# A change to a kernel

A Trainium2 kernel in raw Bass. Each change is traced through the code before it is run; then its result is given, and at the end why.

## The inputs

From the reference program:

~~~python
D_MODEL = 1024
BATCH = 1
SEQ = 512
DEPTH = 2
DEC_BATCH = 8
DEC_SEQ = 1
PAST_LEN = 4096
PAGE_SIZE = 128
N_EVEN = (DEPTH + 1) // 2
N_ODD = DEPTH // 2
CHUNK = 64
CONV_W = 4
EPS = 1e-6
DN_HEADS = 4
DN_DK = 128
DN_DV = 128
DN_QK = DN_HEADS * DN_DK
DN_V = DN_HEADS * DN_DV
DN_CONV_DIM = 2 * DN_QK + DN_V
SSM_HEADS = 8
SSM_P = 64
SSM_INNER = SSM_HEADS * SSM_P
SSM_GROUPS = 2
SSM_N = 128
SSM_CONV_DIM = SSM_INNER + 2 * SSM_GROUPS * SSM_N
MIX_EVEN = DN_V + SSM_INNER
IN_EVEN = DN_CONV_DIM + 2 * DN_HEADS + DN_V + SSM_INNER + SSM_CONV_DIM + SSM_HEADS
GLA_HEADS = 4
GLA_DK = 128
GLA_DV = 256
GLA_K = GLA_HEADS * GLA_DK
GLA_V = GLA_HEADS * GLA_DV
GLA_LR = 16
GLA_NORMALIZER = 16.0
IN_ODD = 2 * GLA_K + 2 * GLA_V + GLA_LR
PEER_HEADS = 8
PEER_DQ = 256
PEER_NKEYS = 128
PEER_TOPK = 16
PEER_N = PEER_NKEYS * PEER_NKEYS
PEER_BLOCK = 256
kernel_name = "hybrid_gdn_ssd_gla_peer_step"
~~~

The reference program's inputs, by name, type and shape:

~~~text
x_prompt: float32 [1, 512, 1024]
x_sample: float32 [8, 1, 1024]
state_dn_conv: float32 [1, 8, 3, 1536]
state_dn: float32 [1, 8, 4, 128, 128]
state_ssm_conv: float32 [1, 8, 3, 1024]
state_ssm: float32 [1, 8, 8, 64, 128]
state_gla: float32 [1, 8, 4, 128, 256]
ln_mix: float32 [2, 1024]
ln_ffn: float32 [2, 1024]
ln_final: float32 [1024]
w_in_even: float32 [1, 1024, 3600]
w_out_even: float32 [1, 1024, 1024]
dn_conv_w: float32 [1, 4, 1536]
dn_a_log: float32 [1, 4]
dn_dt_bias: float32 [1, 4]
dn_norm_w: float32 [1, 128]
ssm_conv_w: float32 [1, 4, 1024]
ssm_conv_b: float32 [1, 1024]
ssm_a_log: float32 [1, 8]
ssm_dt_bias: float32 [1, 8]
ssm_d: float32 [1, 8]
ssm_norm_w: float32 [1, 512]
w_in_odd: float32 [1, 1024, 3088]
gla_w_gate2: float32 [1, 16, 512]
gla_b_gate: float32 [1, 512]
gla_norm_w: float32 [1, 256]
w_out_odd: float32 [1, 1024, 1024]
peer_w_q: float32 [2, 1024, 2048]
peer_keys1: float32 [2, 8, 128, 128]
peer_keys2: float32 [2, 8, 128, 128]
peer_u: float32 [2, 16384, 1024]
peer_v: float32 [2, 16384, 1024]
~~~

## The kernel

This version passes the check below. Parts that the changes do not touch are left out, as marked.

~~~python
import concourse.bass as bass
from concourse import mybir
from contextlib import ExitStack
P = 128
D = 1024
KD = D // P
NP_TOK = 512
NS_TOK = 8
T = 520
EPS = 1e-6
NKEY = 128
TOPK = 16
PH = 8
# ... lines 14 to 27 left out
GEMMS = [("even_in", 28), ("even_out", 8), ("query0", 16), ("odd_in", 24), ("odd_out", 8), ("query1", 16)]
BLOCKS = dict(GEMMS)
BASE = {name: sum(b for _, b in GEMMS[:k]) for k, (name, _) in enumerate(GEMMS)}
NBLOCKS = sum(BLOCKS.values())
S = 4
PAIR_AT = (0, 256)
PAIR_N = (256, 264)
MAXN = 264
TILE_AT = (0, 128, 256, 384, 512)
ROWS = (P, P, P, P, NS_TOK)
ORDER = [(name, p) for names in (("even_in", "even_out", "query0"), ("odd_in", "odd_out", "query1"))
         for p in range(2) for name in names]
FIRST_BLOCK = {k: sum(BLOCKS[n] for n, _ in ORDER[:i]) for i, k in enumerate(ORDER)}
# ... lines 41 to 49 left out
TURNED = [g - n for g, n in enumerate(SUMMED)]
# ... lines 51 to 54 left out
GROUP = 2
def score_no(u, h=PH - 1):
    return h + 1 if u == 0 else PH + u
END = 1 << 30
# ... lines 59 to 66 stand in the diff
    return min(ODD_B + off, FIRST[7] - 1) if p else min(ODD_A + off, FIRST[5] - 1)
def topk_slot(u, off):
    at, _, limit = TOPK_AT[u]
    return -1 if u == 0 else min(at + off, limit)
def step_off(u, i):
# ... lines 72 to 83 stand in the diff
        self.slot = next(work, END)
    def upto(self, now):
        while self.slot <= now:
            self.slot = next(self.work, END)
def build_program(nc, io):
# ... lines 89 to 92 left out
    with ExitStack() as ctx:
        def sb(name, shape, dt=f32):
            return ctx.enter_context(nc.sbuf_tensor(name, shape, dt))
        sems = {}
        def sem(name):
            if name not in sems:
                sems[name] = ctx.enter_context(nc.semaphore(name))
            return sems[name]
        xT = sb("xT", [P, KD, T])
        wring = sb("wring", [P, WSLOTS, KD, P])
        masks = sb("masks", [P, NMASK, P])
# ... lines 104 to 110 stand in the diff
        glr_w = sb("glr_w", [P, KD, 16])
        small_b = sb("small_b", [P, 16])
        a_log = sb("a_log", [P, 12])
        head_w = sb("head_w", [P, 16])
        gate2 = sb("gate2", [17, 512])
        pack = sb("pack", [P, 144])
        ps = ctx.enter_context(nc.psum_tensor("ps", [P, 8, 512], f32))
        ident = masks[:, IDENT, :]
        ones = masks[:, ONES, :]
# ... lines 120 to 136 left out
        hT = sb("hT", [P, KD, MAXN])
# ... lines 138 to 141 left out
        KEEP = 8912
        keep = sb("keep", [P, KEEP])
        SCRATCH = 11400
        scratch = sb("scratch", [P, SCRATCH])
        class Region:
            def __init__(self, of, size, at=0):
                self.of, self.at, self.end = of, at, size
            def take(self, *shape, dt=f32):
                n = 1
                for x in shape:
                    n *= x
                v = self.of[:, self.at:self.at + n]
                self.at += n
                assert self.at <= self.end, (self.at, self.end)
                if dt != f32:
                    v = v.bitcast(dt)
                if len(shape) == 2:
                    v = v.rearrange("p (a b) -> p a b", a=shape[0])
                if len(shape) == 3:
                    v = v.rearrange("p (a b c) -> p a b c", a=shape[0], b=shape[1])
                return v
        ev = Region(keep, KEEP)
        conv = ev.take(20, MAXN)
        gz = ev.take(8, MAXN)
        hist = ev.take(20, 3)
        tail_c = ev.take(3, 20)
        g_raw = ev.take(5, 16)
        g_abs = ev.take(5, 16)
        g_sp = ev.take(5, 16)
        g12 = ev.take(5, 12)
        beta = ev.take(5, 4)
        neg_a = ev.take(12)
        norm_at = ev.at
# ... lines 175 to 180 stand in the diff
        temps = (scan_temps(Region(scratch, SCRATCH)),
                 scan_temps(Region(ring[:, :, :].rearrange("p r d -> p (r d)"), RING * 2 * D)))
        SCAN_BANKS = ((0, 1, 2, 3, 7), (4, 5, 6, 7, 3), (2, 3, 4, 5, 6))
        cv = Region(scratch, SCRATCH)
        buf_c = cv.take(3, 20, NS_TOK)
# ... lines 186 to 191 stand in the diff
        sm_ssm = sm.take(NS_TOK, 512)
        sm_r = sm.take(4, NS_TOK)
# ... lines 194 to 197 left out
        od = Region(keep, KEEP)
        oproj = od.take(24, MAXN)
# ... lines 200 to 205 left out
        nrt = nm.take(MAXN)
        ok = Region(scratch, SCRATCH)
# ... lines 208 to 211 left out
        sm_a2 = ok.take(4, NS_TOK)
        sm_q = ok.take(4, NS_TOK)
# ... lines 214 to 220 stand in the diff
        keys = tk.take(2 * PH, NKEY)
        score = tk.take(2 * PH, NKEY)
        eq = score.rearrange("p a b -> p (a b)").rearrange("p (h c) -> p h c", h=PH)
        cand_at = tk.at
        cand = tk.take(PH, TOPK * TOPK)
        late = Region(scratch, tk.at, cand_at)
# ... lines 227 to 275 left out
        def side_by_side(scan):
            first, second = Strand(scan(0)), Strand(scan(1))
# ... lines 278 to 299 left out
                        sp.wait_ge(sem("gemm_done"), b - WSLOTS + 1)
# ... lines 301 to 303 left out
        def _(pool):
            LAG = RING
            def even(p):
                def at(off):
                    return even_slot(p, off + LAG)
                if p:
                    yield at(E_IN + done_off("even_in", 19))
                    pool.wait_ge(sem("chosen"), 2)
# ... lines 312 to 314 left out
                    pool.dma_start(io["o_conv_s"], new_c).then_inc(sem("conv_stored"), 16)
                    pool.dma_start(io["o_conv_p"], tail_c).then_inc(sem("conv_stored"), 16)
# ... lines 317 to 345 left out
            def odd(p):
                def at(off):
# ... lines 348 to 383 left out
            for u, (L, t) in enumerate(UNITS):
                if t == S:
                    pool.wait_ge(sem("tail_chosen"), L + 1)
                elif u:
                    pool.wait_ge(sem("chosen"), u + 1)
# ... lines 389 to 402 left out
            pool.wait_ge(sem("conv_stored"), 32)
# ... lines 404 to 409 left out
        def _(pe):
            def mm(out, lhsT, rhs, start=True, stop=True):
                return pe.matmul(out, lhsT, rhs, start=start, stop=stop)
            def norm(k, p):
# ... lines 414 to 416 left out
                mm(ps[:, 2, 0:n], ones, nacc[:, 0:n]).then_inc(sem("ssq_ready"), 1)
            def first_scores(h):
                pe.wait_ge(sem("keys_loaded"), 16)
                pe.wait_ge(sem("gemm_free"), FIRST_BLOCK["query0", 0] + 2 * h + 2)
                if h >= 4:
                    pe.wait_ge(sem("score_ready"), score_no(0, h - 4))
# ... lines 423 to 428 stand in the diff
                pe.wait_ge(sem("h_ready") if norm is not None else sem("mix_ready"),
                           norm_no(norm, p) + 1 if norm is not None else 2 * (name == "odd_out") + p + 1)
                for j in range(BLOCKS[name]):
                    b = FIRST_BLOCK[name, p] + j
                    for c in range(KD):
                        if (KD * j + c) % RATE[name] == 0:
                            yield slot(p, off + (KD * j + c) // RATE[name])
                        if c == 0:
                            pe.wait_ge(sem(f"w_loaded{b % WSLOTS}"), 16 * (b // WSLOTS + 1))
                            if b >= 2:
# ... lines 439 to 444 stand in the diff
                        if j == BLOCKS[name] - 1:
                            first_scores(j // 2)
            def scan_even(n):
                slot = even_scan(n)
                q, m = n % 2, n // 2
                A, B, C, E, G = SCAN_BANKS[min(n, 2)]
                (dec, erow, nmat, qkt, kbt, kout, vb, pmat, xmat, vt, qi, xd, xo, nl, btk, eend, gct, egc, b_e, d_end) = temps[n == 1]
                kb, wt, vn = vt, vt, xmat
                at = 128 * (n % 2)
                def col(b):
                    return conv[:, b, at:at + P]
                yield slot(0)
# ... lines 457 to 463 stand in the diff
                    mm(ps[:, A + h // 4, (h % 4) * P:(h % 4 + 1) * P], g12[:, n, h:h + 1].to_broadcast([P, P]), causal)
                yield slot(3)
                mm(ps[:, G, 0:12], causal, g12[:, n, :])
                yield slot(4)
                for h in range(4):
                    last = mm(ps[:, E, h * P:(h + 1) * P], beta[:, n, h:h + 1].to_broadcast([P, P]), ident)
# ... lines 470 to 558 left out
            def sample_even():
# ... lines 560 to 600 left out
                for k in range(4):
                    yield slot(29 + k // 2)
                    for b in range(NS_TOK):
                        last = mm(ps[:, 5, 32 + k * 8 + b:32 + k * 8 + b + 1], sm_ssm[:, b, k * P:(k + 1) * P],
                                  conv[:, 18 + k // 2, c0 + b:c0 + b + 1])
                last.then_inc(sem("sm_y_mm"), 1)
            def even(p):
                n = PAIR_N[p]
# ... lines 609 to 651 stand in the diff
            def scan_odd(n):
                slot = odd_scan(n)
                i, at = n % 2, 128 * (n % 2)
# ... lines 655 to 660 left out
                pe.wait_ge(sem("gemm_free"), FIRST_BLOCK["odd_in", n // 2] + BLOCKS["odd_in"])
# ... lines 662 to 724 left out
            def odd(p):
# ... lines 726 to 728 left out
                pe.wait_ge(sem("htok_ready"), (4, 6)[p])
# ... lines 730 to 744 left out
                    yield from scan_odd(2 * p + i)
                if p:
# ... lines 747 to 763 stand in the diff
                for p in range(3):
                    yield from norm(4, p)
            def choice():
                for u, (L, t) in enumerate(UNITS):
                    rows, p = ROWS[t], t >= 2
                    at = TILE_AT[t] - PAIR_AT[p]
# ... lines 770 to 772 left out
                    pe.wait_ge(sem("gemm_free"), FIRST_BLOCK[name, int(p)] + BLOCKS[name])
                    if u:
                        pe.wait_ge(sem("htok_ready"), max(HTOK[0:u]))
# ... lines 776 to 781 left out
                    if u:
# ... lines 783 to 789 left out
                        last.then_inc(sem("score_mm"), 1)
                    if t != S:
                        yield topk_slot(u, 5)
                        pe.wait_ge(sem("score_ready"), score_no(u))
# ... lines 794 to 800 left out
                    if t == S:
# ... lines 802 to 807 left out
                        pe.wait_ge(sem("chosen"), u + 1)
# ... lines 809 to 821 left out
            for u, (L, t) in enumerate(UNITS):
                if t == S:
                    pe.wait_ge(sem("tail_chosen"), L + 1)
                    pe.wait_ge(sem("htok_ready"), max(HTOK[0:u + 2]))
# ... lines 826 to 849 left out
                rows = ROWS[t]
# ... lines 851 to 856 left out
        def _(act):
            def f(out, in_, func, **k):
                return act.activation(out, in_, func, **k)
            def square(k, p, c):
# ... lines 861 to 864 left out
                elif k % 2:
                    act.wait_ge(sem("gemm_free"), FIRST_BLOCK[("even_out", "odd_out")[k // 2], p] + c + 1)
# ... lines 867 to 870 left out
                f(nsq[:, c % 2, 0:n], xT[:, c, c0:c0 + n], ACT.Square).then_inc(sem("squares_ready"), 1)
            def root(k, p):
                n = norm_cols(k, p)[1]
                act.wait_ge(sem("ssq_ready"), norm_no(k, p) + 1)
                f(nrt[:, 0:n], ps[:, 2, 0:n], ACT.Sqrt, scale=1.0 / D, bias=eps[:, 0:1]).then_inc(sem("root_ready"), 1)
# ... lines 876 to 882 left out
            def copy(name, p, j, dst):
                b = FIRST_BLOCK[name, p] + j
                act.wait_ge(sem("gemm_done"), b + 1)
                f(dst, ps[:, 2 + b % 2, 0:PAIR_N[p]], ACT.Copy).then_inc(sem("gemm_free"), 1)
            def first_scores(h):
                act.wait_ge(sem("score_mm"), score_no(0, h))
                f(score[:, 2 * h:2 * h + 2, :].rearrange("p k i -> p (k i)"),
                  ps[:, 4 + h % 4, 0:2 * P], ACT.Copy).then_inc(sem("score_ready"), 1)
            def query_copies(L, p, slot, off):
                for j in range(2 * PH):
                    yield slot(p, off + done_off(f"query{L}", j) + 1)
                    if p and j == 0:
                        for name, count in ((("even_stored", 64),), (("gla_chunk_stored0", 32), ("gla_chunk_stored1", 32)))[L]:
                            act.wait_ge(sem(name), count)
                    copy(f"query{L}", p, j, query[:, j, 0:PAIR_N[p]])
                    if L == 0 and p == 0 and j >= 4 and j % 2 == 0:
                        first_scores(j // 2 - 2)
# ... lines 900 to 908 stand in the diff
                A, B, C, E, G = SCAN_BANKS[min(n, 2)]
                (dec, erow, nmat, qkt, kbt, kout, vb, pmat, xmat, vt, qi, xd, xo, nl, btk, eend, gct, egc, b_e, d_end) = temps[n == 1]
                kb, wt, vn = vt, vt, xmat
                yield slot(5)
                act.wait_ge(sem(f"dec_ready{q}"), m + 1)
                f(dec, dec, ACT.Exp)
                f(egc, gct, ACT.Exp)
                f(erow, ps[:, A:A + 3, :].rearrange("p b (h i) -> p (b h) i", h=4), ACT.Exp).then_inc(sem(f"erow_ready{q}"), 1)
                for l in range(1, LEVELS):
                    yield slot(12 + 3 * (l - 1))
                    act.wait_ge(sem(f"vt_mm{q}"), 6 * m + l)
                    f(vt, bank4(A), ACT.Copy).then_inc(sem(f"vt_ready{q}"), 1)
                yield slot(29)
                act.wait_ge(sem(f"end_mm{q}"), 4 * m + 1)
                f(wt, bank4(E), ACT.Copy, scale=-1.0).then_inc(sem(f"end_copied{q}"), 1)
                yield slot(30)
                act.wait_ge(sem(f"end_mm{q}"), 4 * m + 2)
                f(vn, bank4(A), ACT.Copy).then_inc(sem(f"end_copied{q}"), 1)
            def even(p):
                n = PAIR_N[p]
                yield from norm(0, p)
                for j in range(28):
                    yield even_slot(p, E_IN + done_off("even_in", j) + 1)
                    if j < 20:
# ... lines 933 to 935 left out
                        act.wait_ge(sem("gemm_done"), b + 1)
# ... lines 937 to 941 left out
                        copy("even_in", p, j, stage[:, j % 2, 3:3 + n])
                    else:
                        copy("even_in", p, j, gz[:, j - 20, 0:n])
                    if j % 4 == 1 and 4 < j < 24:
                        i = j // 4 - 1
# ... lines 947 to 952 stand in the diff
                if p:
# ... lines 954 to 980 stand in the diff
                    for i in range(2):
                        yield from scan_even(2 * p + i)
                if p:
                    yield even_slot(1, E_SAMPLE)
                    act.wait_ge(sem("even_group"), 5)
                    f(sm_val[0:NS_TOK, 0:12], g12[0:NS_TOK, 4, :], ACT.Exp).then_inc(sem("sm_exp"), 1)
                yield even_slot(p, E_MIX)
                act.wait_ge(sem("mixed"), p + 1)
                f(sq8[:, 0:4, 0:n], hT[:, 0:4, 0:n], ACT.Square).then_inc(sem("sq_ready"), 1)
# ... lines 990 to 998 stand in the diff
                slot = odd_scan(n)
                yield slot(1)
                act.wait_ge(sem("dm_ready"), n + 1)
                f(e_q, dm, ACT.Exp)
                f(e_k, dm, ACT.Exp, scale=-1.0)
                f(e_b, bt, ACT.Exp)
                f(dl, dl, ACT.Exp).then_inc(sem("exps_ready"), 1)
# ... lines 1006 to 1008 left out
            def odd(p):
# ... lines 1010 to 1020 left out
                f(gk2, gk2, ACT.Exp, scale=-1.0).then_inc(sem("act_gk"), 1)
                if p:
                    f(sm_a2, sm_a2, ACT.Exp, scale=-1.0).then_inc(sem("act_gk"), 1)
                act.wait_ge(sem("act_gk"), (1, 4)[p])
                f(gk2, gk2, ACT.Ln, bias=eps[:, 2:3]).then_inc(sem("act_gk"), 1)
                if p:
                    f(sm_a2, sm_a2, ACT.Ln, bias=eps[:, 2:3]).then_inc(sem("act_gk"), 1)
                    yield odd_slot(p, O_GK + 5)
                    act.wait_ge(sem("sm_gk"), 1)
                    f(sm_a, sm_a, ACT.Exp, scale=1.0 / 16).then_inc(sem("sm_alpha"), 1)
                for i in range(2):
                    yield from scan_odd(2 * p + i)
                    if i == 0:
                        yield odd_scan(2 * p)(8)
                        act.wait_ge(sem("gemm_free"), FIRST_BLOCK["odd_in", p] + 24)
                        f(oproj[:, 16:24, 0:n], oproj[:, 16:24, 0:n], ACT.Silu).then_inc(sem("gz_ready"), 1)
                yield odd_slot(p, O_MIX[p])
                act.wait_ge(sem("mixed"), 3 + p)
                if p:
                    act.wait_ge(sem("gla_chunk_stored0"), 32)
# ... lines 1041 to 1047 stand in the diff
                act.wait_ge(sem("params"), 16 * NLOADS)
                act.wait_ge(sem("eps_ready"), 1)
# ... lines 1050 to 1054 left out
            def choice():
                for u, (L, t) in enumerate(UNITS):
                    rows = ROWS[t]
# ... lines 1058 to 1062 left out
                    if u:
                        act.wait_ge(sem("score_mm"), score_no(u))
                        act.wait_ge(sem("chosen"), u)
# ... lines 1066 to 1069 left out
                    if t != S:
# ... lines 1071 to 1079 left out
                        last.then_inc(sem("htok_ready"), 1)
# ... lines 1081 to 1083 left out
                    f(v, v, ACT.Exp).then_inc(sem("best_exp"), 1)
# ... lines 1085 to 1087 left out
            for u, (L, t) in enumerate(UNITS):
                for k in range(COUNT[u]):
# ... lines 1090 to 1095 left out
                    f(gated[:, s:s + 1], act_v[:, s:s + 1], ACT.Copy, scale=gate).then_inc(sem("gated"), 1)
                    if not ASIDE[g]:
# ... lines 1098 to 1105 left out
                        f(dst, src, ACT.Copy, scale=gated[:, s:s + 1]).then_inc(sem("weighed"), 1)
# ... lines 1107 to 1113 left out
                rows = ROWS[t]
                f(otok[0:rows].rearrange("p (b i) -> p b i", b=2), ps[0:rows, 0:2, :], ACT.Copy).then_inc(sem("otok_ready"), 1)
            front.upto(END - 1)
        @block.vector
        def _(dve):
            tt, stt, tsc, cp = dve.tensor_tensor, dve.scalar_tensor_tensor, dve.tensor_scalar, dve.tensor_copy
            SUB, ADD, MUL = ALU.subtract, ALU.add, ALU.mult
            scale = float(P) ** -0.5
# ... lines 1122 to 1158 left out
            def residual(name, p, k):
                c0, n = PAIR_AT[p], PAIR_N[p]
                slot = norm_slot(k, p)
                for j in range(KD):
                    yield slot(done_off(name, j) + 1)
                    b = FIRST_BLOCK[name, p] + j
                    dve.wait_ge(sem("gemm_done"), b + 1)
                    x = xT[:, j, c0:c0 + n]
                    tt(x, ps[:, 2 + b % 2, 0:n], x, ADD).then_inc(sem("gemm_free"), 1)
# ... lines 1168 to 1172 left out
            def conv_block(p, j):
                b = FIRST_BLOCK["even_in", p] + j
                dve.wait_ge(sem("gemm_free"), b + 1)
# ... lines 1176 to 1184 left out
            def conv_sample():
# ... lines 1186 to 1188 left out
                dve.wait_ge(sem("chosen"), 2)
                tt(acc_c, x_new, wcol(3), MUL)
                cp(tail_c.rearrange("p k n -> p n k"), ends[:, :, 0:3])
                for k in range(3):
                    tt(tmp_c, buf_c[:, k], wcol(k), MUL)
                    dve.drain()
                    tt(acc_c, acc_c, tmp_c, ADD)
                    cp(new_c[:, k], x_new if k == 2 else buf_c[:, k + 1])
# ... lines 1197 to 1218 stand in the diff
                    cp(g_raw[0:NS_TOK, 4, :], ps[0:NS_TOK, 4, 32:48])
                signal("gates_read")
                tt(g_raw[:, r], g_raw[:, r], small_b[:, :].rearrange("p (a c) -> p a c", a=1).to_broadcast([P, count, 16]), ADD)
                dve.drain()
                stt(g_abs[:, r], g_raw[:, r], -1.0, g_raw[:, r], MUL, ALU.max)
                tsc(g_sp[:, r], g_raw[:, r], 0.0, None, ALU.max)
                signal("gates_abs")
            def gates_even_end(p):
                count = 2 + p
                r = slice(2 * p, 2 * p + count)
                dve.wait_ge(sem("gates_act"), p + 1)
                tt(g_sp[:, r], g_sp[:, r], g_abs[:, r], ADD)
                if p == 0:
                    tsc(neg_a, neg_a, -1.0, None, MUL)
                dve.drain()
                tt(g12[:, r], g_sp[:, r, 0:12], neg_a.rearrange("p (a c) -> p a c", a=1).to_broadcast([P, count, 12]), MUL)
                signal("g_ready")
            def scan_even(n):
                slot = even_scan(n)
                q, m = n % 2, n // 2
                A, B, C, E, G = SCAN_BANKS[min(n, 2)]
# ... lines 1240 to 1242 left out
                at = 128 * (n % 2)
# ... lines 1244 to 1326 left out
            def sample_even():
# ... lines 1328 to 1388 left out
                cp(hT[:, 4:8, S_], ps[:, 5, 32:64].rearrange("p (h b) -> p h b", h=4))
            def mix_even(p):
                n = PAIR_N[p]
                signal("mixed")
                yield even_slot(p, E_MIX)
                dve.wait_ge(sem("gz_ready"), p + 1)
                for k in range(4):
# ... lines 1396 to 1415 stand in the diff
                if p == 0:
                    dve.drain()
                    dve.memset(stage[:, :, 0:3], 0.0)
                for j in range(20):
# ... lines 1420 to 1432 stand in the diff
                else:
                    dve.wait_ge(sem("conv_stored"), 32)
# ... lines 1435 to 1443 stand in the diff
            def gates_odd(p):
                yield odd_slot(p, O_GK + 3)
# ... lines 1446 to 1449 left out
                stt(gk2, gk, -2.0, g2, MUL, ADD)
# ... lines 1451 to 1473 left out
            def scan_odd(n):
                slot = odd_scan(n)
                at = 128 * (n % 2)
# ... lines 1477 to 1510 left out
            def sample_odd():
# ... lines 1512 to 1514 left out
                tsc(sm_q, oproj[:, 0:4, 256:264], scale, None, MUL).then_inc(sem("sm_q_ready"), 1)
                dve.wait_ge(sem("sm_alpha"), 1)
                for q in range(4):
# ... lines 1518 to 1526 left out
                    for b in range(2):
                        yield slot(5 + 9 * q + b)
                        dve.wait_ge(sem("gla_rows"), q + 1)
                        for h in range(4):
                            s = sm_gla[q % 2][:, b * 4 + h, :]
                            o = 256 + 2 * q + b
                            stt(s, ps[:, 2 + 2 * b + h // 2, (h % 2) * 256:(h % 2) * 256 + 256], oproj[:, 4 + h, o:o + 1], s, MUL, ADD)
                    signal("gla_states_new")
                yield slot(11 + 27)
                dve.wait_ge(sem("gla_o_mm"), 4)
                cp(hT[:, :, 256:264], ps[:, 6, 0:64].rearrange("p (k b) -> p k b", k=8))
# ... lines 1538 to 1551 stand in the diff
                signal("mix_ready")
            def odd(p):
# ... lines 1554 to 1563 left out
            def mixers():
                for c, v in enumerate((EPS, P * EPS, 1.0)):
                    dve.memset(eps[:, c:c + 1], v)
                dve.memset(g_raw, 0.0)
# ... lines 1568 to 1573 stand in the diff
                    for p in range(2):
                        yield from layer(p)
                for p in range(3):
                    yield from norm(4, p)
            def topk_step(u, i):
                L, t = UNITS[u]
                rows = ROWS[t]
                R = slice(0, rows)
                if i == 0:
                    dve.wait_ge(sem("score_ready"), score_no(u))
# ... lines 1584 to 1642 left out
                elif i == 137:
                    dve.sem_inc(sem("chosen"), 1)
# ... lines 1645 to 1655 left out
            def first_choice(h):
                dve.wait_ge(sem("score_ready"), score_no(0, h + GROUP - 1))
                halves, heads = range(2 * h, 2 * h + 2 * GROUP), range(h, h + GROUP)
# ... lines 1659 to 1698 left out
                stt(picked[:, 0, cols], ids[:, 0, cols], float(NKEY), ids[:, 1, cols], MUL, ADD).then_inc(sem("first_picked"), 1)
            def sample_choice(u, L):
# ... lines 1701 to 1703 left out
                dve.wait_ge(sem("score_ready"), score_no(u))
# ... lines 1705 to 1794 left out
            for u, (L, t) in enumerate(UNITS):
                if t != S:
                    dve.wait_ge(sem("htok_ready"), HTOK[u])
# ... lines 1798 to 1802 left out
                for k in range(COUNT[u]):
# ... lines 1804 to 1813 left out
                    stt(x, x, 1.0, h, MUL, MUL, accum_out=pre[:, g % SMALL:g % SMALL + 1]).then_inc(sem("dotted"), 1)
# ... lines 1815 to 1850 left out
def kernel(**inp):
# ... lines 1852 to 1854 left out
    A = {k: np.asarray(v) for k, v in inp.items()}
    f = np.ascontiguousarray
    def rows(w):
# ... lines 1858 to 1864 left out
    qk, v_in, glr, og = np.split(wo, [1024, 2048, 2064], axis=1)
# ... lines 1866 to 1870 left out
    ins = dict(
# ... lines 1872 to 1878 left out
        small_w=rows(np.concatenate([a_in, dt_in, b_in], axis=1)),
        glr_w=rows(glr),
        head_w=np.concatenate([cols(A["dn_norm_w"][0]), cols(A["ssm_norm_w"][0]),
# ... lines 1882 to 1885 left out
        a_log=np.concatenate([A["dn_a_log"][0], A["ssm_a_log"][0]])[None],
# ... lines 1887 to 1917 left out
~~~

## The check

Each version is built for the chip and then run in the instruction-level simulator with its race detector on. The run must end, and the outputs must be finite and agree with the reference within bounds. A version can fail by a data race, a semaphore race, a deadlock, NaN or inf, wrong values, a read of memory that it has not written, or a refusal by the build. The simulator fills memory that was never written with NaN and refuses most reads of bytes that still belong to an earlier tile.

## Change 1, to the kernel above

~~~diff
--- before.py
+++ after.py
@@ -59,8 +59,8 @@
 EVEN_B, ODD_A, ODD_B = 0, 260, 521
 RATE = {"even_in": 6, "even_out": 6, "query0": 6, "odd_in": 4, "odd_out": 4, "query1": 4}
 LEAD = 2
-TOPK_AT = [(-1, 1, -1), (0, 4, 127), (213, 5, 255), (256, 5, 383), (290, 6, 511),
-           (432, 2, 519), (521, 5, 647), (732, 5, 775), (777, 6, 903), (793, 3, 911)]
+TOPK_AT = [(-1, 1, -1), (0, 4, 127), (211, 5, 255), (256, 5, 383), (290, 6, 511),
+           (434, 2, 519), (521, 5, 647), (734, 5, 775), (777, 6, 903), (793, 3, 911)]
 def even_slot(p, off):
     return min(EVEN_B + off, FIRST[2] - 1) if p else -1
 def odd_slot(p, off):
@@ -72,12 +72,14 @@
     return 5 + i // TOPK_AT[u][1]
 def done_off(name, j):
     return (KD * j + KD - 1) // RATE[name]
-E_NORM, E_IN, E_GATE, E_L2, E_SCAN, E_SCAN_LEN = 0, 8, 46, 52, 56, 37
-E_SAMPLE, E_MIX, E_OUT, E_QUERY = 130, 166, 173, 190
+E_NORM, E_IN, E_SCAN, E_SCAN_LEN = 0, 8, 50, 37
+E_SAMPLE, E_MIX, E_OUT, E_QUERY = 124, 160, 171, 188
 SKEW = 8
 O_NORM, O_IN, O_GK, O_SCAN, O_SCAN_LEN = 0, 13, 62, 70, 18
 O_SAMPLE = 106
-O_MIX, O_OUT, O_QUERY = (107, 148), (115, 156), (137, 178)
+O_MIX, O_OUT, O_QUERY = (107, 148), (117, 158), (139, 180)
+L2, SAMPLE_L2, MIX, ODD_MIX = (1, 3), 4, (2, 5), (6, 7)
+SQ_L2, SQ_SAMPLE, SQ_MIX, SQ_ODD = (1, 4), 5, (3, 7), (8, 9)
 class Strand:
     def __init__(self, work):
         self.work = work
@@ -104,7 +106,7 @@
         ln = sb("ln", [P, 5, KD])
         iota = sb("iota", [P, TOPK])
         oneh = sb("oneh", [P, NS_TOK * NS_TOK])
-        eps = sb("eps", [P, 4])
+        eps = sb("eps", [P, 6])
         conv_w = sb("conv_w", [P, 20, 4])
         conv_b = sb("conv_b", [P, 20])
         small_w = sb("small_w", [P, KD, 16])
@@ -175,6 +177,8 @@
         stage = ev.take(2, MAXN + 3)
         ends = ev.take(20, 3 + NS_TOK)
         x_new = ends[:, :, 3:3 + NS_TOK]
+        root_rows = ev.take(MAXN)
+        sample_sq = stage[:, 0, 0:8 * NS_TOK].rearrange("p (h b) -> p h b", h=8)
         def scan_temps(sc):
             return [sc.take(12, P), sc.take(12, P)] + [sc.take(4, P) for _ in range(11)] + \
                 [sc.take(4, 512), sc.take(2, P), sc.take(12), sc.take(12), sc.take(12), sc.take(4), sc.take(8)]
@@ -186,6 +190,7 @@
         new_c = cv.take(3, 20, NS_TOK)
         acc_c = cv.take(20, NS_TOK)
         tmp_c = cv.take(20, NS_TOK)
+        sq_qk = Region(scratch, SCRATCH, cv.at).take(8, 256)
         sq8 = Region(scratch, SCRATCH, 9000).take(8, MAXN)
         sm = Region(scratch, 9000)
         sm_dn = sm.take(32, P)
@@ -214,7 +219,6 @@
         og = Region(scratch, SCRATCH)
         sm_gla = [og.take(8, 256) for _ in range(2)]
         o_sq = og.take(8, MAXN)
-        o_r = og.take(4, MAXN)
         assert og.at <= ok.at - 96
         tk = Region(scratch, SCRATCH)
         query = tk.take(2 * PH, MAXN)
@@ -423,6 +427,35 @@
                 for k in (2 * h, 2 * h + 1):
                     last = mm(ps[:, 4 + h % 4, (k % 2) * P:(k % 2 + 1) * P], query[:, k, 0:P], keys[:, k, :])
                 last.then_inc(sem("score_mm"), 1)
+            def head_sums(out, squares, heads, first=True, final=True):
+                for i, h in enumerate(heads):
+                    last = mm(out, oneh[:, NS_TOK * h:NS_TOK * h + NS_TOK], squares(i),
+                              first and i == 0, final and i == len(heads) - 1)
+                if final:
+                    last.then_inc(sem("sums_ready"), 1)
+            def head_rows(outs, n):
+                for h, out in enumerate(outs):
+                    last = mm(out, ident[0:NS_TOK, h:h + 1].to_broadcast([NS_TOK, P]), root_rows[0:NS_TOK, 0:n])
+                last.then_inc(sem("rows_ready"), 1)
+            def even_gates(p, i):
+                if p and i == 0:
+                    pe.wait_ge(sem("htok_ready"), 2)
+                rows = NS_TOK if i == 2 else P
+                for c in range(KD):
+                    last = mm(ps[0:rows, 4, 16 * i:16 * i + 16], hT[:, c, i * P:i * P + rows], small_w[:, c, :],
+                              c == 0, c == KD - 1)
+                if i == 1 + p:
+                    last.then_inc(sem("gates_mm"), 1)
+            def beside_even_in(p, j):
+                if j in range(3, 5 + p):
+                    even_gates(p, j - 3)
+                if j == 14:
+                    pe.wait_ge(sem("sq_ready"), SQ_L2[p])
+                    head_sums(ps[0:NS_TOK, 5, 0:256], lambda b: sq_qk[:, b, :], range(8))
+                if j == 18:
+                    pe.wait_ge(sem("gates_read"), p + 1)
+                    pe.wait_ge(sem("inverse"), L2[p])
+                    head_rows([ps[:, 4 + b // 2, (b % 2) * 256:(b % 2) * 256 + 256] for b in range(8)], 256)
             def gemm(name, p, slot, off, norm):
                 n = PAIR_N[p]
                 yield slot(p, off)
@@ -439,6 +472,8 @@
                                 pe.wait_ge(sem("gemm_free"), b - 1)
                         last = mm(ps[:, 2 + b % 2, 0:n], wring[:, b % WSLOTS, c, :], hT[:, c, 0:n], c == 0, c == KD - 1)
                     last.then_inc(sem("gemm_done"), 1)
+                    if name == "even_in":
+                        beside_even_in(p, j)
                     if (name, p) == ("query0", 0) and j % 2 == 1:
                         if j > 1:
                             first_scores(j // 2 - 1)
@@ -457,7 +492,9 @@
                 pe.wait_ge(sem("g_ready"), n // 2 + 1)
                 if n != 1:
                     pe.wait_ge(sem("even_group"), n + 1)
-                pe.wait_ge(sem("l2_done"), 2 * (n // 2) + 2)
+                pe.wait_ge(sem("l2_done"), n // 2 + 1)
+                pe.wait_ge(sem("conv_silu"), 5 + 6 * (n // 2))
+                pe.wait_ge(sem("gemm_free"), FIRST_BLOCK["even_in", n // 2] + BLOCKS["even_in"])
                 for h in range(12):
                     if h % 4 == 0:
                         yield slot(h // 4)
@@ -609,43 +646,28 @@
                 yield from norm(0, p)
                 yield from gemm("even_in", p, even_slot, E_IN, 0)
                 if p:
-                    pe.wait_ge(sem("htok_ready"), 2)
-                tiles = (0, 1) if p == 0 else (0, 1, 2)
-                for i in tiles:
-                    rows = NS_TOK if i == 2 else P
-                    for c in range(KD):
-                        if c % 4 == 0:
-                            yield even_slot(p, E_GATE + 2 * i + c // 4)
-                        last = mm(ps[0:rows, 4, 16 * i:16 * i + 16], hT[:, c, i * P:i * P + rows], small_w[:, c, :],
-                                  c == 0, c == KD - 1)
-                last.then_inc(sem("gates_mm"), 1)
-                for r in range(2):
-                    yield even_slot(p, E_L2 + 2 * r)
-                    pe.wait_ge(sem("gates_read"), p + 1)
-                    pe.wait_ge(sem("sq_ready"), 4 * p + r + 1)
-                    if r:
-                        pe.wait_ge(sem("roots_ready"), 4 * p + r)
-                    for b in range(4):
-                        last = mm(ps[:, 4 + b, 0:n], ones, sq8[:, 4 * r + b, 0:n])
-                    last.then_inc(sem("sums_ready"), 1)
+                    yield even_slot(p, E_SCAN)
+                    pe.wait_ge(sem("sq_ready"), SQ_SAMPLE)
+                    head_sums(ps[0:NS_TOK, 7, 0:NS_TOK], lambda b: sample_sq[:, b, :], range(8))
                 if p == 0:
                     side_by_side(scan_even)
                 else:
-                    for i in range(2):
-                        yield from scan_even(2 * p + i)
-                if p:
+                    yield from scan_even(2)
+                    yield even_slot(p, E_SCAN + E_SCAN_LEN)
+                    pe.wait_ge(sem("inverse"), SAMPLE_L2)
+                    head_rows([ps[:, 7, 64 + NS_TOK * h:64 + NS_TOK * h + NS_TOK] for h in range(8)], NS_TOK)
+                    yield from scan_even(3)
                     yield from sample_even()
-                yield even_slot(p, E_MIX)
+                yield even_slot(p, E_MIX + 3)
                 pe.wait_ge(sem("mixed"), p + 1)
-                pe.wait_ge(sem("sq_ready"), 4 * p + 3)
-                for b in range(4):
-                    last = mm(ps[:, 4 + b, 0:n], ones, sq8[:, b, 0:n])
-                last.then_inc(sem("sums_ready"), 1)
-                yield even_slot(p, E_MIX + 1)
-                pe.wait_ge(sem("sq_ready"), 4 * p + 4)
-                for b in range(4):
-                    last = mm(ps[:, 2 + b // 2, 0:n], ones, sq8[:, 4 + b, 0:n], b % 2 == 0, b % 2 == 1)
-                last.then_inc(sem("sums_ready"), 1)
+                pe.wait_ge(sem("sq_ready"), SQ_MIX[p] - 1)
+                head_sums(ps[0:NS_TOK, 4, 0:n], lambda b: sq8[:, b, 0:n], range(4), final=False)
+                yield even_slot(p, E_MIX + 4)
+                pe.wait_ge(sem("sq_ready"), SQ_MIX[p])
+                head_sums(ps[0:NS_TOK, 4, 0:n], lambda b: sq8[:, 4 + b, 0:n], (4, 4, 5, 5), first=False)
+                yield even_slot(p, E_MIX + 8)
+                pe.wait_ge(sem("inverse"), MIX[p])
+                head_rows([ps[:, b, 0:n] for b in (4, 5, 6, 7, 2, 3)], n)
                 yield from gemm("even_out", p, even_slot, E_OUT, None)
                 yield from norm(1, p)
                 yield from gemm("query0", p, even_slot, E_QUERY, 1)
@@ -747,17 +769,17 @@
                     yield from sample_odd()
                 yield odd_slot(p, O_MIX[p])
                 pe.wait_ge(sem("mixed"), 3 + p)
-                pe.wait_ge(sem("sq_ready"), 9 + p)
-                for b in range(8):
-                    if b == 4:
-                        yield odd_slot(p, O_MIX[p] + 1)
-                    last = mm(ps[:, 4 + b // 2, 0:n], ones, o_sq[:, b, 0:n], b % 2 == 0, b % 2 == 1)
-                last.then_inc(sem("sums_ready"), 1)
+                pe.wait_ge(sem("sq_ready"), SQ_ODD[p])
+                head_sums(ps[0:NS_TOK, 4, 0:n], lambda b: o_sq[:, b, 0:n], (0, 0, 1, 1, 2, 2, 3, 3))
+                yield odd_slot(p, O_MIX[p] + 6)
+                pe.wait_ge(sem("inverse"), ODD_MIX[p])
+                head_rows([ps[:, 4 + h, 0:n] for h in range(4)], n)
                 yield from gemm("odd_out", p, odd_slot, O_OUT[p], None)
                 yield from norm(3, p)
                 yield from gemm("query1", p, odd_slot, O_QUERY[p], 3)
             def mixers():
                 pe.wait_ge(sem("params"), 16 * NLOADS)
+                pe.wait_ge(sem("eps_ready"), 1)
                 for layer in (even, odd):
                     for p in range(2):
                         yield from layer(p)
@@ -900,9 +922,19 @@
                 if L == 0 and p == 0:
                     first_scores(PH - 2)
                     first_scores(PH - 1)
-            def roots(count, out, in_, scale, e):
+            def roots(count, in_, scale, bias):
                 act.wait_ge(sem("sums_ready"), count)
-                f(out, in_, ACT.Sqrt, scale=scale, bias=eps[:, e:e + 1]).then_inc(sem("roots_ready"), 1)
+                f(root_rows[0:NS_TOK, 0:in_.shape[1]], in_, ACT.Sqrt, scale=scale, bias=bias).then_inc(sem("roots_ready"), 1)
+            R8 = slice(0, NS_TOK)
+            def gates_even(p):
+                r = slice(2 * p, 2 * p + 2 + p)
+                act.wait_ge(sem("gates_abs"), p + 1)
+                f(g_abs[:, r], g_abs[:, r], ACT.Exp, scale=-1.0).then_inc(sem("gates_exp"), 1)
+                if p == 0:
+                    f(neg_a, a_log[:, :], ACT.Exp)
+                act.wait_ge(sem("gates_exp"), p + 1)
+                f(g_abs[:, r], g_abs[:, r], ACT.Ln, bias=eps[:, 2:3])
+                f(beta[:, r], g_raw[:, r, 12:16], ACT.Sigmoid).then_inc(sem("gates_act"), 1)
             def scan_even(n):
                 slot = even_scan(n)
                 q, m = n % 2, n // 2
@@ -947,6 +979,15 @@
                         act.wait_ge(sem("conv_done"), 20 * p + 4 * i + 4)
                         x = conv[:, 4 * i:4 * i + 4, 0:256]
                         f(x, x, ACT.Silu).then_inc(sem("conv_silu"), 1)
+                    if j == 8:
+                        gates_even(p)
+                    if j == 10:
+                        act.wait_ge(sem("conv_silu"), 5 * p + 2)
+                        if p:
+                            act.wait_ge(sem("score_mm"), score_no(1))
+                        f(sq_qk, conv[:, 0:8, 0:256], ACT.Square).then_inc(sem("sq_ready"), 1)
+                    if j == 14:
+                        roots(L2[p], ps[R8, 5, 0:256], eps[R8, 3:4], eps[R8, 4:5])
                 yield even_slot(p, E_IN + done_off("even_in", 27) + 2)
                 act.wait_ge(sem("gemm_free"), FIRST_BLOCK["even_in", p] + 28)
                 f(gz[:, :, 0:n], gz[:, :, 0:n], ACT.Silu).then_inc(sem("gz_ready"), 1)
@@ -954,27 +995,11 @@
                     act.wait_ge(sem("conv_done"), 41)
                     x = conv[:, :, 256:264]
                     f(x, x, ACT.Silu).then_inc(sem("conv_silu"), 1)
-                yield even_slot(p, E_L2 - 1)
-                act.wait_ge(sem("conv_silu"), 5 + 6 * p)
                 if p:
-                    act.wait_ge(sem("chosen"), 2)
-                    act.wait_ge(sem("conv_stored"), 32)
-                f(sq8[:, 0:4, 0:n], conv[:, 0:4, 0:n], ACT.Square).then_inc(sem("sq_ready"), 1)
-                yield even_slot(p, E_L2)
-                f(sq8[:, 4:8, 0:n], conv[:, 4:8, 0:n], ACT.Square).then_inc(sem("sq_ready"), 1)
-                r = slice(2 * p, 2 * p + 2 + p)
-                yield even_slot(p, E_L2 + 1)
-                roots(4 * p + 1, sq8[:, 0:4, 0:n], ps[:, 4:8, 0:n], float(P), 1)
-                yield even_slot(p, E_L2 + 2)
-                act.wait_ge(sem("gates_abs"), p + 1)
-                f(g_abs[:, r], g_abs[:, r], ACT.Exp, scale=-1.0).then_inc(sem("gates_exp"), 1)
-                if p == 0:
-                    f(neg_a, a_log[:, :], ACT.Exp)
-                act.wait_ge(sem("gates_exp"), p + 1)
-                f(g_abs[:, r], g_abs[:, r], ACT.Ln, bias=eps[:, 2:3])
-                f(beta[:, r], g_raw[:, r, 12:16], ACT.Sigmoid).then_inc(sem("gates_act"), 1)
-                yield even_slot(p, E_L2 + 3)
-                roots(4 * p + 2, sq8[:, 4:8, 0:n], ps[:, 4:8, 0:n], 1.0, 0)
+                    act.wait_ge(sem("conv_silu"), 11)
+                    f(sample_sq, conv[:, 0:8, 256:264], ACT.Square).then_inc(sem("sq_ready"), 1)
+                    yield even_slot(p, E_SCAN + 2)
+                    roots(SAMPLE_L2, ps[R8, 7, 0:NS_TOK], eps[R8, 3:4], eps[R8, 4:5])
                 if p == 0:
                     side_by_side(scan_even)
                 else:
@@ -990,9 +1015,8 @@
                 yield even_slot(p, E_MIX + 1)
                 act.wait_ge(sem("ssm_gated"), p + 1)
                 f(sq8[:, 4:8, 0:n], hT[:, 4:8, 0:n], ACT.Square).then_inc(sem("sq_ready"), 1)
-                roots(4 * p + 3, sq8[:, 0:4, 0:n], ps[:, 4:8, 0:n], 1.0 / P, 0)
-                yield even_slot(p, E_MIX + 2)
-                roots(4 * p + 4, sq8[:, 4:6, 0:n], ps[:, 2:4, 0:n], 1.0 / 256, 0)
+                yield even_slot(p, E_MIX + 4)
+                roots(MIX[p], ps[R8, 4, 0:n], eps[R8, 5:6], eps[R8, 0:1])
                 yield from norm(1, p)
                 yield from query_copies(0, p, even_slot, E_QUERY)
             def scan_odd(n):
@@ -1041,7 +1065,7 @@
                     act.wait_ge(sem("gla_chunk_stored1"), 32)
                 f(o_sq[:, :, 0:n], hT[:, :, 0:n], ACT.Square).then_inc(sem("sq_ready"), 1)
                 yield odd_slot(p, O_MIX[p] + 2)
-                roots(9 + p, o_r[:, :, 0:n], ps[:, 4:8, 0:n], 1.0 / 256, 0)
+                roots(ODD_MIX[p], ps[R8, 4, 0:n], 1.0 / 256, eps[R8, 0:1])
                 yield from norm(3, p)
                 yield from query_copies(1, p, odd_slot, O_QUERY[p])
             def mixers():
@@ -1197,22 +1221,19 @@
                     dve.drain()
                 tt(conv[:, :, 256:264], acc_c, conv_b[:, :].rearrange("p (n a) -> p n a", a=1).to_broadcast([P, 20, NS_TOK]), ADD)
                 signal("conv_done")
-            def l2_scale(p, r):
-                n = PAIR_N[p]
-                for b in range(0, 4, 2):
-                    yield even_slot(p, E_L2 + 2 + 2 * r + b // 2)
-                    if b == 0:
-                        dve.wait_ge(sem("roots_ready"), 4 * p + r + 1)
-                    v = sq8[:, 4 * r + b:4 * r + b + 2, 0:n]
-                    dve.reciprocal(v, v)
-                    dve.drain()
-                    x = conv[:, 4 * r + b:4 * r + b + 2, 0:n]
-                    tt(x, x, v, MUL)
+            def inverse(count, n):
+                dve.wait_ge(sem("roots_ready"), count)
+                r = root_rows[0:NS_TOK, 0:n]
+                dve.reciprocal(r, r).then_inc(sem("inverse"), 1)
+            def l2_scale(p):
+                dve.wait_ge(sem("rows_ready"), L2[p])
+                for b in range(0, 8, 4):
+                    x = conv[:, b:b + 4, 0:256]
+                    tt(x, x, ps[:, 4 + b // 2:6 + b // 2, :].rearrange("p a (c i) -> p (a c) i", c=2), MUL)
                 signal("l2_done")
             def gates_even(p):
                 count = 2 + p
                 r = slice(2 * p, 2 * p + count)
-                yield even_slot(p, E_GATE + 2 * count)
                 dve.wait_ge(sem("gates_mm"), p + 1)
                 cp(g_raw[:, 2 * p:2 * p + 2, :], ps[:, 4, 0:32].rearrange("p (n c) -> p n c", n=2))
                 if p:
@@ -1396,20 +1417,17 @@
                     stt(hT[:, 4 + k, 0:n], conv[:, 12 + k, 0:n], head_w[:, 5 + k:6 + k], hT[:, 4 + k, 0:n], MUL, ADD)
                 dve.drain()
                 tt(hT[:, 4:8, 0:n], hT[:, 4:8, 0:n], gz[:, 4:8, 0:n], MUL).then_inc(sem("ssm_gated"), 1)
-                for b in range(0, 6, 2):
-                    yield even_slot(p, E_MIX + 2 + b // 2)
-                    dve.wait_ge(sem("roots_ready"), 4 * p + 3 + b // 4)
-                    v = sq8[:, b:b + 2, 0:n]
-                    dve.reciprocal(v, v)
-                    dve.drain()
-                    if b < 4:
-                        x = hT[:, b:b + 2, 0:n]
-                        tt(x, x, v, MUL)
-                        dve.drain()
-                        stt(x, x, head_w[:, 0:1], gz[:, b:b + 2, 0:n], MUL, MUL)
+                yield even_slot(p, E_MIX + 2)
+                dve.wait_ge(sem("sq_ready"), SQ_MIX[p] - 1)
+                x = hT[:, 0:4, 0:n]
+                stt(x, x, head_w[:, 0:1], gz[:, 0:4, 0:n], MUL, MUL)
                 yield even_slot(p, E_MIX + 5)
+                inverse(MIX[p], n)
+                yield even_slot(p, E_MIX + 8)
+                dve.wait_ge(sem("rows_ready"), MIX[p])
+                tt(x, x, ps[:, 4:8, 0:n], MUL)
                 for k in range(4):
-                    stt(hT[:, 4 + k, 0:n], hT[:, 4 + k, 0:n], head_w[:, 1 + k:2 + k], sq8[:, 4 + k // 2, 0:n], MUL, MUL)
+                    stt(hT[:, 4 + k, 0:n], hT[:, 4 + k, 0:n], head_w[:, 1 + k:2 + k], ps[:, 2 + k // 2, 0:n], MUL, MUL)
                 signal("mix_ready")
             def even(p):
                 yield from norm(0, p)
@@ -1420,13 +1438,20 @@
                     yield even_slot(p, E_IN + done_off("even_in", j) + 2)
                     dve.drain()
                     conv_block(p, j)
+                    if j == 6:
+                        gates_even(p)
+                    if j == 10:
+                        gates_even_end(p)
+                    if j == 14:
+                        inverse(L2[p], 256)
+                    if j == 18:
+                        l2_scale(p)
                 if p:
                     yield even_slot(p, E_IN + done_off("even_in", 22) + 2)
                     conv_sample()
-                yield from gates_even(p)
-                yield from l2_scale(p, 0)
-                gates_even_end(p)
-                yield from l2_scale(p, 1)
+                if p:
+                    yield even_slot(p, E_SCAN + 3)
+                    inverse(SAMPLE_L2, NS_TOK)
                 if p == 0:
                     dve.memset(state[:, :], 0.0)
                     signal("even_group")
@@ -1435,9 +1460,12 @@
                 if p == 0:
                     side_by_side(scan_even)
                 else:
-                    for i in range(2):
-                        yield from scan_even(2 * p + i)
-                if p:
+                    yield from scan_even(2)
+                    yield even_slot(p, E_SCAN + E_SCAN_LEN + 3)
+                    dve.wait_ge(sem("rows_ready"), SAMPLE_L2)
+                    x = conv[:, 0:8, 256:264]
+                    tt(x, x, ps[:, 7, 64:128].rearrange("p (h b) -> p h b", h=8), MUL)
+                    yield from scan_even(3)
                     yield from sample_even()
                 yield from mix_even(p)
                 yield from residual("even_out", p, 1)
@@ -1538,14 +1566,15 @@
             def mix_odd(p):
                 n = PAIR_N[p]
                 signal("mixed")
-                for b in range(0, 4, 2):
-                    yield odd_slot(p, O_MIX[p] + 3 + b // 2)
-                    dve.wait_ge(sem("roots_ready"), 9 + p)
-                    dve.reciprocal(o_r[:, b:b + 2, 0:n], o_r[:, b:b + 2, 0:n])
-                    dve.drain()
-                    for k in range(2 * b, 2 * b + 4):
-                        stt(hT[:, k, 0:n], hT[:, k, 0:n], head_w[:, 9 + k % 2:10 + k % 2], o_r[:, k // 2, 0:n], MUL, MUL)
-                yield odd_slot(p, O_MIX[p] + 5)
+                yield odd_slot(p, O_MIX[p] + 3)
+                inverse(ODD_MIX[p], n)
+                for k in range(8):
+                    if k % 4 == 0:
+                        yield odd_slot(p, O_MIX[p] + 6 + k // 4)
+                    if k == 0:
+                        dve.wait_ge(sem("rows_ready"), ODD_MIX[p])
+                    stt(hT[:, k, 0:n], hT[:, k, 0:n], head_w[:, 9 + k % 2:10 + k % 2], ps[:, 4 + k // 2, 0:n], MUL, MUL)
+                yield odd_slot(p, O_MIX[p] + 7)
                 dve.wait_ge(sem("gz_ready"), 3 + p)
                 dve.drain()
                 tt(hT[:, :, 0:n], hT[:, :, 0:n], oproj[:, 16:24, 0:n], MUL)
@@ -1568,6 +1597,11 @@
                 dve.memset(oneh[:, :], 0.0)
                 dve.drain()
                 dve.memset(oneh[:, 0:NS_TOK * NS_TOK:NS_TOK + 1], 1.0)
+                for c, (low, high) in enumerate(((float(P), 1.0), (P * EPS, EPS), (1.0 / P, 1.0 / 256))):
+                    dve.memset(eps[:, 3 + c:4 + c], high)
+                dve.drain()
+                for c, (low, high) in enumerate(((float(P), 1.0), (P * EPS, EPS), (1.0 / P, 1.0 / 256))):
+                    dve.memset(eps[0:4, 3 + c:4 + c], low)
                 signal("eps_ready")
                 dve.wait_ge(sem("params"), 16 * NLOADS)
                 for layer in (even, odd):
~~~

### Trace

1. Hunks, in order.
- TOPK_AT and the slot constants move; L2, SAMPLE_L2, MIX, ODD_MIX and SQ_* are new counts.
- `eps` grows to 6 columns. `root_rows`, `sample_sq` (in `stage`) and `sq_qk` (in scratch) are new; `o_r` goes.
- PE: `head_sums`, `head_rows`, `even_gates`, `beside_even_in` are new. Gates and q/k norm move inside even_in; banks 4 to 7, plus 2 and 3 for the mix. Scan waits change. `mixers` waits `eps_ready`.
- ACT: `roots` writes `root_rows`; gates and q/k squares move to j=8, 10, 14; the old L2 block and its waits on `chosen` and `conv_stored` go.
- DVE: `inverse`, `l2_scale`, both mixes and the setup of `eps` columns 3 to 5 change.

2. Space. In keep: conv 5280, gz 2112 (7392), hist and tail_c 120 (7512), three gate arrays 240 (7752), g12 60, beta 20, neg_a 12 (7844), stage 534 (8378), ends 220 (8598), root_rows 264 (8862). KEEP is 8912, so `take` does not assert. In scratch, cv ends at 480+480+160+160 = 1280, and `sq_qk` covers 1280 to 3328. The `eps` growth is 8 bytes per partition.

3. Is the head algebra right? `oneh[:, 0:64:9]` sets columns 0, 9, ..., 63. The slice `oneh[:, 8h:8h+8]` is therefore all ones in its column h alone, so row h of the [8, n] result receives head h's sum and other rows add zero. Groups (4,4,5,5) and (0,0,1,1,...) give 256-wide sums. Unused rows become sqrt(EPS), whose inverse is finite. `head_rows` contracts `ident[0:8, h]`, broadcast to 128 columns, with `root_rows[0:8]`: every output partition gets row h. Correct.

4. Scales. Rows 0 to 3 of columns 3 and 4 hold P and P*EPS, rows 4 to 7 hold 1 and EPS. These are the old q and k parameters. Column 5 holds 1/P and 1/256, again the old values. A `dve.drain()` separates the high memset from the low one. PE's first use of `oneh` is closed by `pe.wait_ge(sem("eps_ready"), 1)`.

5. Counts. `sums_ready`, and likewise `roots_ready`, `inverse` and `rows_ready`, rise in the order L2 p0 = 1, mix p0 = 2, L2 p1 = 3, sample = 4, mix p1 = 5, odd 6 and 7. The constants agree. `sq_ready`: sq_qk 1, mix 2 and 3, sq_qk 4, sample 5, mix 6 and 7, odd 8 and 9. These agree with SQ_*, including `SQ_MIX[p] - 1` for the first half. `conv_silu` has 5 in p0, then 5 plus the sample: 11 = 5 + 6. For the squares, `5 * p + 2` means the silus at j=5 and j=9. `l2_done` rises once per pair, matching `n // 2 + 1`. Any unprinted wait on it cannot be seen.

6. Does even_in lock up? PE emits gates after j=3, 4 (and 5); DVE j=6 waits `gates_mm`; ACT j=8 waits `gates_abs`; DVE j=10 waits `gates_act`. ACT j=10 squares; PE j=14 waits them, after its own `gemm_done`. ACT j=14 copies first and then waits the sums. DVE j=14 inverts, PE j=18 waits `inverse`, DVE j=18 waits `rows_ready`. PE reaches block 18 with blocks up to 16 freed. Slots in p=1 run 15 (PE), 19 (DVE), 20 (ACT), 24 (DVE), and 23 (ACT), 27 (PE), 28 (ACT), 29 (DVE), 33 (PE), 35 (DVE): each consumer lies after its producer.

7. In p=1, PE waits `htok_ready` 2 at j=3, slot 13, formerly slot 46. Unit 1's printed PE transposes start at `topk_slot(u, 5)`, slot 5. ACT's matching copy has an unprinted slot; its `chosen` wait is for 1, from unit 0 at slot -1. No cycle shows.

8. Does `sq_qk` in p=1 overwrite live `query` data (0 to 4224)? Its readers are the scores of units 0 and 1, ending at `score_no(1)` = 9. ACT has `act.wait_ge(sem("score_mm"), score_no(1))`. keys start at 4224, so the DVE choice of unit 1 in score and cand is not touched. conv_sample's buffers stop at 1280. The later scan temps overlap it, but DVE passes `inverse` only after PE's sums have read it.

9. The removed `chosen` and `conv_stored` waits guarded sq8 at 9000, over cand. sq8 is now written only in the mix, after `mixed`, which DVE signals after its own waits on `chosen` 2 and `conv_stored` 32. Ordered.

10. L2 banks. Gates use bank 4; `head_rows` overwrites it after `gates_read`. Sums in bank 5 are read by ACT, and the rows wait `inverse`, which follows that read. `l2_scale` views two banks as [P, 4, 256], matching bank `4 + b // 2`, column `(b % 2) * 256`. It has one PSUM input, within the PSUM page's limit of the Trainium skill.

11. Sample path. sample_sq reuses stage after `conv_done` 41, past every conv_block. PE writes bank 7 at slot 50: is DVE's L2 read of bank 7 over? `sq_ready` 5 follows `conv_done` 41, which DVE signals after j=18. Scans 2 and 3 use banks 2 to 6, so bank 7 survives until the `tt` on `ps[:, 7, 64:128]`. That scaling precedes DVE's scan_even(3) and hence its later signals; sample_even's first wait is not printed.

12. `root_rows` reuse. Each ACT write waits a `sums_ready` which PE raises after its previous `head_rows`; TensorE matmuls complete in order. The norm scratch may share these bytes, its base being unprinted. Norm(0) finishes before even_in, and norm(1) starts from `gemm_free` of even_out, which PE issues after `head_rows`. Either layout is ordered.

13. Even mix. DVE waits the first squares before rescaling hT[0:4]. The second write of x comes after `rows_ready`, which rests on the reciprocal's completion behind the first stt. Rows go to banks 4, 5, 6, 7, 2, 3. Banks 2 and 3 were freed of even_in's copies by the scan's new wait on all even_in blocks and of DVE's later reads by `mixed`, and even_out waits `mix_ready` before rewriting them. The odd mix has the same order, with banks 4 to 7.

14. DVE formerly learnt of the v silus through the L2 roots. The L2 roots at j=14 still cover the v silu at j=13; the PE scan now waits `conv_silu`, and in pair 0 DVE learns of the last silu, at j=21, through PE's results. DVE's first scan lines are left out; in pair 0 a read of blocks 16 to 19 before its first PE wait would race, but nothing printed shows one.

15. Query ends. Even: 188 + 21 + 1 = 210 before 211. Odd: 260 + 139 + 31 + 1 = 431 before 434, and 521 + 180 + 31 + 1 = 733 before 734. All hold.

16. No printed line yields a fault. The riskiest new access is `sq_qk` over the old queries, closed by the wait on `score_no(1)`. Remaining doubt sits in unprinted waits: `l2_done`, DVE's first scan read and ACT's htok slot. The forecast is a pass.

Verdict before the run: it passes the check (chance of passing: 80 in 100).

### Result

The version passed the check. It also gave the right result on a Trainium2 chip.

## Why change 1 passed

A near version failed with a data race:

~~~text
PsumBankConflict: PSUM bank conflict (core 0): PE WRITE(ps) and the earlier Activation READ(ps) both use PSUM bank 2, partitions 0-31, and nothing orders them: the earlier instruction is Activation instruction #87 and engine PE is only synchronized with Activation instructions through #86.
Prior Instruction I-11561 : ACT Activation wait:S[gemm_done]>=27 out=[dt.float32@keep_set+6864:[[8912, 128], [1, 256]]] in=[dt.float32@ps_set+1024:[[4096, 128], [1, 256]], 0, 1, 0] func=ActivationFunctionType.Copy  update:S[gemm_free]++1
[cut]
~~~

From that version to this one:

~~~diff
--- before.py
+++ after.py
@@ -495,4 +495,5 @@
                 pe.wait_ge(sem("l2_done"), n // 2 + 1)
                 pe.wait_ge(sem("conv_silu"), 5 + 6 * (n // 2))
+                pe.wait_ge(sem("gemm_free"), FIRST_BLOCK["even_in", n // 2] + BLOCKS["even_in"])
                 for h in range(12):
                     if h % 4 == 0:
@@ -982,5 +983,5 @@
                         gates_even(p)
                     if j == 10:
-                        act.wait_ge(sem("conv_silu"), 6 * p + 2)
+                        act.wait_ge(sem("conv_silu"), 5 * p + 2)
                         if p:
                             act.wait_ge(sem("score_mm"), score_no(1))
~~~

The place most easily broken is the handover of PSUM banks 2 and 3 from even_in to the first scan. In the near version's message the Activation read waits `gemm_done` 27 and writes keep element 6864 = 5280 + 6·264: the copy of block 26 into `gz`, read from bank 2 + 26 % 2 = 2. The PE write is not named; likely it is `scan_even(0)` at h = 8, which writes `ps[:, A + h // 4, ...]` with A = 0, so bank 2.

PE's own gemm at block 27 waits only `gemm_free` 26, which covers copies 0 to 25. `conv_silu` 5 comes at j = 21, before the `gz` copies of blocks 22 to 27, so the block-26 copy stays unordered.

The line that closes it is `pe.wait_ge(sem("gemm_free"), FIRST_BLOCK["even_in", n // 2] + BLOCKS["even_in"])`, 28 for pair 0. The other changed line, `5 * p + 2`, has the same value in pair 0 and plays no part in this race. Before the change, PE waited on `sq_ready`, raised by squares that ACT issued after every copy; those squares moved to j = 10, and PE's wait on them to j = 14.

The rule is in the message and on the skill's PSUM page: two engines on one bank and quadrant at once collide, so the hand-over needs a semaphore.

The trace in hindsight. Step 13 comes nearest: it credits "the scan's new wait on all even_in blocks", but only for the mix. No step follows the scan's own first write into bank 2 after the `gz` copies, the access the near version raced on; step 5 checks `conv_silu` 5 without noting that it fires at j = 21. Step 16's choice of `sq_qk` as the riskiest access is not what the near version raced on.

Step 7 is false in "printed PE transposes": only the slot and the `score_ready` wait are printed, the matmuls are left out. Its "formerly slot 46" is off by one: the old wait stood before the yield of slot 46, in slot 45. Step 9 is wrong that `conv_stored` guarded sq8: the two DMAs it counts read `new_c` (480 to 960 of scratch) and `tail_c`, not bytes under sq8. The recounted totals, slots and counts of steps 2, 5, 6 and 15 hold. Steps 7, 11, 12 and 14 rest partly on left-out lines; the pass settles those doubts for this build.

To carry over. When a norm step that ran between a gemm and the next user of its PSUM banks is moved earlier, check which semaphore now orders the last evacuation copies before the first matmul into each bank; a count raised before those copies does not cover them.
